# A change to a kernel

A Trainium2 kernel in raw Bass. Each change is traced through the code before it is run; then its result is given, and at the end why.

## The inputs

From the reference program:

~~~python
D_MODEL = 2048
BATCH = 1
SEQ = 256
DEPTH = 1
DEC_BATCH = 8
DEC_SEQ = 4
PAST_LEN = 1024
PAGE_SIZE = 128
D_MIX = D_MODEL
D_SSD = D_MIX // 2
SSD_HEAD_DIM = 64
SSD_HEADS = D_SSD // SSD_HEAD_DIM
SSD_GROUPS = 2
SSD_STATE = 128
SSD_CONV = 4
SSD_CHUNK = 128
CONV_DIM = D_SSD + 2 * SSD_GROUPS * SSD_STATE
D_ATT = D_MIX - D_SSD
ATT_HEAD_DIM = 128
ATT_HEADS = D_ATT // ATT_HEAD_DIM
Q_BLOCK = 128
SB_BIAS_INIT = -7.0
D_FF = 5632
FFN_CONV = 3
IN_DIM = D_SSD + CONV_DIM + SSD_HEADS + 3 * D_ATT
EPS = 1e-6
kernel_name = 'hybrid_ssd_stickbreak_convffn_step'
~~~

The reference program's inputs, by name, type and shape:

~~~text
x_prompt: float32 [1, 256, 2048]
x_sample: float32 [8, 4, 2048]
c_prompt: float32 [1, 2048]
c_sample: float32 [8, 2048]
cache_k: float32 [1, 80, 128, 8, 128]
cache_v: float32 [1, 80, 128, 8, 128]
page_table: int32 [8, 8]
state_ssm: float32 [1, 8, 16, 64, 128]
state_conv: float32 [1, 8, 3, 1536]
state_ffn_conv: float32 [1, 8, 2, 11264]
w_ada: float32 [1, 2048, 12288]
b_ada: float32 [1, 12288]
g_pre_mix: float32 [1, 2048]
g_post_mix: float32 [1, 2048]
g_pre_ffn: float32 [1, 2048]
g_post_ffn: float32 [1, 2048]
w_in: float32 [1, 2048, 5648]
conv_w: float32 [1, 4, 1536]
conv_b: float32 [1, 1536]
dt_bias: float32 [1, 16]
a_log: float32 [1, 16]
d_skip: float32 [1, 16]
g_ssd_norm: float32 [1, 1024]
sb_bias: float32 [1, 8]
w_out: float32 [1, 2048, 2048]
w_ffn_in: float32 [1, 2048, 11264]
ffn_conv_w: float32 [1, 3, 11264]
ffn_conv_b: float32 [1, 11264]
w_ffn_out: float32 [1, 5632, 2048]
~~~

## The kernel

This version passes the check below. Parts that the changes do not touch are left out, as marked.

~~~python
from contextlib import ExitStack
import concourse.bass as bass
from concourse import mybir
F32 = mybir.dt.float32
F32R = mybir.dt.float32r
I32 = mybir.dt.int32
ALU = mybir.AluOpType
ACT = mybir.ActivationFunctionType
ds = bass.ds
P = 128
SSD_CHUNK = 128
KCONV = 4
# ... lines 13 to 23 left out
        self.eng, self.sem, self.base, self.n = eng, sem, 0, 0
# ... lines 25 to 31 left out
    def link(self, ins):
        self.mark(ins)
        self.settle()
    def enter(self, i, first, per):
        self.outer, self.per = self.value(), per
# ... lines 37 to 58 left out
def hybrid_step(nc, x_prompt, x_sample, c_prompt, c_sample, cache_k, cache_v, page_table, state_ssm, state_conv,
# ... lines 60 to 63 left out
    _, SEQ, DM = x_prompt.shape
    NB, LS, _ = x_sample.shape
    TS = NB * LS
# ... lines 67 to 69 left out
    _, _, HS, PD, NS = state_ssm.shape
    DSSD = HS * PD
    SC = DSSD // P
    CD = conv_w.shape[2]
    XC = CD // P
    G = (CD - DSSD) // (2 * NS)
    GCH = SC // G
    _, NPOOL, PAGE, HA, DH = cache_k.shape
# ... lines 78 to 87 left out
    COL_DT = DSSD + CD
# ... lines 89 to 111 left out
    assert NT == 2 and TS == 32 and SEQ == 256 and PD == 64 and NS == P and DH == P and PAGE == P
    assert ZX_GROUPS == 5 and QKV_GROUPS == 6 and KC == 16 and FC % MC == 0 and G == 2 and NPG == 8
    ctx = ExitStack()
    with ctx:
        BASE = -(-nc.sbuf_base // 32) * 32
        at = lambda name, shape, off, dt=F32: nc.alloc_sbuf_tensor_at(name, shape, dt, offset=BASE + off)
        CH = T * 4
        UNIT = QC * GC * 4
        WREG = RING * UNIT
# ... lines 121 to 137 left out
        ident = keep("ident", [P, P])
# ... lines 139 to 159 left out
        D = cur[0]
# ... lines 161 to 174 left out
        hf = at("hf", [P, QC, T], D + 91648)
        wdt = at("wdt", [P, KC, HS], D + 87552)
        arow = at("arow", [P, GC], D + 89600)
        dtraw = at("dtraw", [HS, T], D + 99840)
        pages = at("pages", [P, PLACES, HA, DH], D)
        kstage = at("kstage", [P, NT + 1, DATT], 0)
        vtok = at("vtok", [P, NT + 1, DATT], D + 87552)
        kt_a, kt_b = (at(n, [P, 2, HA, P], off) for n, off in (("kt_a", WREG), ("kt_b", 22528)))
        oT = at("oT", [P, AC, T], WREG + 8192)
        pz = [at(f"pz{k}", [P, 3 * P], D + 78336 + 1536 * k) for k in range(2)]
        pa = [at(f"pa{k}", [P, 3 * P], D + 84480 + 1536 * k) for k in range(2)]
        psp = [at(f"psp{k}", [P, 3 * P], D + 33792 + 1536 * k) for k in range(2)]
        pw = [at(f"pw{k}", [P, 3 * P], D + 81408 + 1536 * k) for k in range(2)]
        o_new = at("o_new", [P, HA, TS], WREG + 25088)
        dz, da, dsp = (at(n, [P, NPG, HA, LS], WREG + 26624 + 1024 * i) for i, n in enumerate(("dz", "da", "dsp")))
        dw = at("dw", [P, 2, NPG, HA, LS], WREG + 18432)
        ccol = at("ccol", [P, 3, 27, 4], WREG + 26624)
        cout = at("cout", [27 * 4, 3, P], WREG + 26624 + 1536)
        zrow = at("zrow", [P, 2, P], WREG + 17408)
        later_pages = at("later_pages", [P, NPG, HA, LS], WREG + 21504)
        qmask = at("qmask", [P, HA * (HQ + LS)], WREG + 22528)
        orow = at("orow", [P, 2, P], D + 32768)
        sp_new = at("sp_new", [TS, HA, TS], WREG + 30848)
        xc = at("xc", [P, XC, T], D)
        xraw = at("xraw", [P, XC, T], 0)
        ctmp = at("ctmp", [P, XC, TS], 13824)
        dtT, dA_T, t1, t2, t3 = (at(n, [HS, T], 15360 + CH * i) for i, n in enumerate(("dtT", "dA_T", "t1", "t2", "t3")))
        xdt_tok = at("xdt_tok", [P, NT + 1, DSSD], D + 87552)
        xde_s = at("xde_s", [TS, DSSD], D + 26112)
        B_tok = at("B_tok", [P, NT + 1, G, NS], D + 33792)
        yoff_s = at("yoff_s", [P, SC, TS], D + 32256)
        xde = at("xde", [P, 3, DSSD], D + 46080)
# ... lines 207 to 216 stand in the diff
        hnew = at("hnew", [P, 2, SC, NS], WREG)
        eaE = at("eaE", [P, SC, P + TS], WREG + 8192)
        cbm = at("cbm", [P, G, T], WREG + 28800)
        dec, sco = ([at(f"{n}{k}", [P, 2, NT, P], off) for k, off in enumerate(o)]
                    for n, o in (("dec", (D + 22016, D + 24064)), ("sco", (WREG + 20224, WREG + 22528))))
        h1T = at("h1T", [P, DSSD], D + 46080)
        acT = at("acT", [HS, T], WREG + 31104)
        bm_s = at("bm_s", [TS, G, NS], D + 30208)
        ytmp = at("ytmp", [P, SC, P], WREG + 15616)
        rg = at("rg", [P, G, T], D + 55296)
        sq1 = at("sq1", [P, SC, T], D + 46080)
        yhi = at("yhi", [P, SC, T], D, F32R)
        ylo = at("ylo", [P, SC, T], D + SC * CH, F32R)
        mT = at("mT", [P, KC, T], D + 16 * CH)
        sq2 = at("sq2", [P, KC, T], D + 32 * CH)
        h2f = at("h2f", [P, KC, T], D + 48 * CH)
        h2hi = at("h2hi", [P, KC, T], D, F32R)
        h2lo = at("h2lo", [P, KC, T], D + 16 * CH, F32R)
        fT = at("fT", [P, KC, T], D + 32 * CH)
        UP = SEQ + KFFN - 1 + NB * (LS + KFFN - 1)
        ghi = at("ghi", [P, MC, T], D + 55296, F32R)
        glo = at("glo", [P, MC, T], D + 59904, F32R)
        fw = at("fw", [P, 4, 2, MC], D + 64512)
        ug = at("ug", [P, MC, UP], D + 73728)
        uv = at("uv", [P, MC, UP], D + 78624)
        cg = at("cg", [P, MC, UP], D + 83520)
        cv = at("cv", [P, MC, UP], D + 88416)
        pcol = at("pcol", [P, 2 * FC, 2], D + 93312)
        gt = at("gt", [P, MC, T], D + 94016)
        x2tok = at("x2tok", [P, NT + 1, DM], D)
        fcomp = at("fcomp", [P, 11, P], D + 24576)
        FREE = ring.slot[len(ring.slot) - RING - 1]
# ... lines 249 to 257 left out
        ps = ctx.enter_context(nc.psum_tensor("ps", [P, 8, 512], F32))
        def sem(name):
            return ctx.enter_context(nc.semaphore(name))
        raw_full = [sem(f"raw_full{j}") for j in range(DEPTHS[0])]
        hi_ready, lo_ready, w_used = sem("hi_ready"), sem("lo_ready"), sem("w_used")
        pair_full, pair_act, pair_dve = sem("pair_full"), sem("pair_act"), sem("pair_dve")
        ada_row, fold_full, mod_ready = sem("ada_row"), sem("fold_full"), sem("mod_ready")
        in_c, in_vec, in_ctx, in_x, in_misc = (sem(n) for n in ("in_c", "in_vec", "in_ctx", "in_x", "in_misc"))
        consts = sem("consts")
        pool_c, act_c, dve_c = sem("pool_c"), sem("act_c"), sem("dve_c")
        rows_T = sem("rows_T")
        rows_out, ctx_out = sem("rows_out"), sem("ctx_out")
        x_T, x_out = sem("x_T"), sem("x_out")
        c_ready = sem("c_ready")
        sq_ready, sum_ready, root_ready = sem("sq_ready"), sem("sum_ready"), sem("root_ready")
        xr_ready, hp_ready, hs_ready = sem("xr_ready"), sem("hp_ready"), sem("hs_ready")
        h_hi, h_lo = sem("h_hi"), sem("h_lo")
        dt_full, dt_out = sem("dt_full"), sem("dt_out")
        tok_full, ktok_out, vtok_out, tok_dma = sem("tok_full"), sem("ktok_out"), sem("vtok_out"), sem("tok_dma")
        ccol_ready, ccol_T, ccol_out, ccol_dma = sem("ccol_ready"), sem("ccol_T"), sem("ccol_out"), sem("ccol_dma")
        z_full, z_e, z_sp, tail_full, w_e, w_ready, o_full, o_out = (
            sem(n) for n in ("z_full", "z_e", "z_sp", "tail_full", "w_e", "w_ready", "o_full", "o_out"))
        z_na = sem("z_na")
        w_d = sem("w_d")
        page_full = [sem(f"page_full{j}") for j in range(PLACES)]
        kT_full, kT_act, kT_dve = sem("kT_full"), sem("kT_act"), sem("kT_dve")
        zrow_out, z_T, dn_suffix, orow_out, o_T = (sem(n) for n in ("zrow_out", "z_T", "dn_suffix", "orow_out", "o_T"))
        qb_ready, page_scored, page_summed = sem("qb_ready"), sem("page_scored"), sem("page_summed")
        dn_na, dn_e, dn_sp, dtail_full, dn_d, dn_w, do_out = (
            sem(n) for n in ("dn_na", "dn_e", "dn_sp", "dtail_full", "dn_d", "dn_w", "do_out"))
        ov_hi, ov_lo = sem("ov_hi"), sem("ov_lo")
        conv_done, silu_done = sem("conv_done"), sem("silu_done")
# ... lines 290 to 296 stand in the diff
        y_hi, y_lo = sem("y_hi"), sem("y_lo")
        x2_ready = sem("x2_ready")
        f_u, f_c, f_s, f_gt, f_hi, f_lo, f_ctx, f_col = (
            sem(n) for n in ("f_u", "f_c", "f_s", "f_gt", "f_hi", "f_lo", "f_ctx", "f_col"))
        out_dma = sem("out_dma")
        tile_full, tile_summed = sem("tile_full"), sem("tile_summed")
        gf_prompt, gf_sample, gf_T, gf_out = (sem(n) for n in ("gf_prompt", "gf_sample", "gf_T", "gf_out"))
        y_ready, y_dma = sem("y_ready"), sem("y_dma")
        fc_o = sem("fc_o")
        (dt_na, dt_act, dA_full, dA_ready, ac_full, ac_out, ac_exp, eaE_made,
         acE_full, xdt_full, xdt_out, B_full, bh_out, cbm_made, xde_made, yo_full, yo_out,
         z_silu, y_gated, ysq_ready, y_normed, f_add) = (
            sem(n) for n in ("dt_na", "dt_act", "dA_full", "dA_ready", "ac_full", "ac_out",
                             "ac_exp", "eaE_made", "acE_full", "xdt_full", "xdt_out", "B_full",
                             "bh_out", "cbm_made", "xde_made", "yo_full", "yo_out",
                             "z_silu", "y_gated", "ysq_ready", "y_normed", "f_add"))
        ysrow_out, ys_T_full = sem("ysrow_out"), sem("ys_T_full")
        ssm_dma, g1_ready, m_gained = sem("ssm_dma"), sem("g1_ready"), sem("m_gained")
        w_ada_v, w_in_v, w_out_v, w_fi_v, w_fo_v = w_ada[0], w_in[0], w_out[0], w_ffn_in[0], w_ffn_out[0]
        SH1, SC1, G1, SH2, SC2, G2 = (k * KC for k in range(6))
        V_PRE_MIX, V_POST_MIX = (0, MODC), (0, MODC + KC)
        V_PRE_FFN, V_POST_FFN = (1, 0), (1, KC)
        V_CW, V_CB, V_GS = 2 * KC, 2 * KC + KCONV * XC, 2 * KC + (KCONV + 1) * XC
        NPAGES = NB * NPG
        LAG = 13
        LAST_SLOT = NPAGES + LAG + 2
        PAGE_ORDER = [(kind, n - lag) for n in range(NPAGES + LAG) for kind, lag in (("k", 0), ("v", LAG)) if 0 <= n - lag < NPAGES]
        PAGE_PLACE = [(n if n < PLACES else n % 4) if kind == "k" else 4 + n % 4 for kind, n in PAGE_ORDER]
        OWN_BLOCK, FIRST_HEAD, EVERY = 2, 14, 6
        def place_of(kind, n):
            i = PAGE_ORDER.index((kind, n))
            return PAGE_PLACE[i], 16 * PAGE_PLACE[:i + 1].count(PAGE_PLACE[i])
# ... lines 329 to 381 left out
        def _(sp):
            pos = Place()
            def load(src):
                u = pos.u
                if ring.free[u]:
                    sp.wait_ge(w_used, ring.free[u])
                sp.dma_start(landed_at(u), src).then_inc(raw_full[ring.slot[u]], 16)
# ... lines 389 to 398 left out
                if kind == "a":
                    ada()
                else:
                    q, g = product_of(pos.g)
                    load(rows(w_in_v, q, g * GC if g < ZX_GROUPS else COL_Q + (g - ZX_GROUPS) * GC))
                    pos.g += 1
            sp.wait_ge(w_used, BEFORE_OUT)
            sp.wait_ge(in_misc, 16 * 6)
            for i, (kind, n) in enumerate(PAGE_ORDER):
                place = PAGE_PLACE[i]
                if place in PAGE_PLACE[:i]:
                    old, last = PAGE_ORDER[max(j for j in range(i) if PAGE_PLACE[j] == place)]
                    if old == "k":
                        sp.wait_ge(kT_full, 2 * (last + 1))
                    else:
                        sp.wait_ge(page_summed, last + 1)
                pg = sp.value_load(ptab[0:1, n:n + 1], min_val=0, max_val=NPOOL - 1)
                cache = cache_k if kind == "k" else cache_v
                sp.dma_start(pages[:, place], cache[0][ds(pg, 1)].rearrange("o k h d -> (o k) h d"))\
                    .then_inc(page_full[place], 16)
            sp.wait_ge(page_summed, NPAGES - 2)
            sp.wait_ge(tok_dma, 16 * 6)
            def mixing(kinds):
                for kind in kinds:
                    if kind == "a":
                        ada()
                    else:
                        q, g = product_of(pos.g)
                        load(rows(w_out_v, q, g * GC))
                        pos.g += 1
            for b in range(NB):
                if b == 2:
# ... lines 431 to 440 stand in the diff
            def fo(r):
                for n in range(RING):
                    load(w_fo_v[r * GC:(r + 1) * GC, n * GC:(n + 1) * GC].rearrange("(q p) n -> p q n", p=P))
            def round_(r, out):
                for s in range(2):
                    for j in range(RING):
                        load(rows(w_fi_v, j, r * GC + s * DFF))
                if out:
                    fo(r - 1)
            for r in range(FC // MC):
                round_(r, r > 0)
            fo(FC // MC - 1)
            for n in range(2 * NT + 2):
                t, late = divmod(n, 2)
                cols = slice(DM - GC, DM) if late else slice(0, DM - GC)
                sp.wait_ge(y_ready, n + 1)
                if t < NT:
                    sp.dma_start(y_prompt[0, t * P:(t + 1) * P, cols], x2tok[:, t, cols]).then_inc(y_dma, 16)
                else:
                    sp.dma_start(y_sample.rearrange("b t d -> (b t) d")[:, cols], x2tok[0:TS, t, cols]).then_inc(y_dma, 16)
            sp.wait_ge(y_dma, 16 * (2 * NT + 2))
        @block.gpsimd
        def _(pool):
            c = Count(pool, pool_c)
            ge, fill = ALU.is_ge, 0.0
            pool.memset(cs[:], 0.0).then_inc(consts, 1)
            for m, v in ((ident, 0.0), (fourth, 0.0), (ones, 1.0), (incl, 1.0), (later, 1.0), (cmask, 1.0), (sel, 1.0), (incl_s, 1.0),
                         (later_s, 1.0), (before_s, 1.0), (seq_of, 1.0)):
                c.mark(pool.memset(m[:], v))
            c.settle()
            def keep_where(m, pattern, base, cm):
                c.mark(pool.affine_select(out=m, in_=m, compare_op=ge, fill=fill, base=base, pattern=pattern,
                                          channel_multiplier=cm))
            c.mark(pool.affine_select(out=ident[:], in_=ident[:], compare_op=ALU.not_equal, fill=1.0, base=0,
# ... lines 475 to 483 left out
            keep_where(sel[:], [[P, SC], [1, P]], 0, -PD)
# ... lines 485 to 489 left out
            keep_where(sel[:], [[-P, SC], [-1, P]], PD - 1, PD)
# ... lines 491 to 543 left out
            pool.dma_start(ssm_prompt[0, 0].rearrange("(c a) d n -> (a d) c n", a=P // PD), hnew[:, 1]).then_inc(ssm_dma, 16)
            for b in range(NB):
                pool.wait_ge(hn_out, b + 1)
                pool.dma_start(ssm_sample[0, b].rearrange("(c a) d n -> (a d) c n", a=P // PD), hnew[:, b % 2])\
# ... lines 548 to 586 left out
        def _(pe):
            pos = Place()
            mm = nc.tensor.matmul
            def tr(out, in_, k):
                return nc.tensor.transpose(out, in_, ident[0:k, 0:k])
# ... lines 592 to 663 left out
            for k in range(KC):
                i = tr(ps[:, 1, 256 + k * NSEQ:256 + (k + 1) * NSEQ], crow[:, k * P:(k + 1) * P], NSEQ)
# ... lines 666 to 682 left out
            for k in range(KC):
                i = tr(ps[:, 0, k * TS:(k + 1) * TS], xrow[0:TS, NT, k * P:(k + 1) * P], TS)
            i.then_inc(x_T, 1)
            for n in range(4 * NT):
# ... lines 687 to 692 left out
                for m in range(4):
                    c0 = (g * 4 + m) * P
                    i = tr(ps[:, bank, m * P:(m + 1) * P], xrow[:, t, c0:c0 + P], P)
# ... lines 696 to 698 left out
            for n in range(2):
                k = P if n == 0 else 2 * KC + (KCONV + 1) * XC + SC
                i = tr(ps[:, 2, n * P:n * P + k], vrow[0:k, n, :], k)
# ... lines 702 to 723 left out
            for n in range(3):
                i = tr(ps[:, 3, n * 96:(n + 1) * 96], srow[0:96, n, :], 96)
            for n in range(4):
                i = tr(ps[:, 4, n * P:n * P + 2 * FC], vrow[0:2 * FC, 2 + n, :], 2 * FC)
            for n in range(11):
                i = tr(ps[:, (5, 6, 1)[n // 4], (n % 4) * P:(n % 4 + 1) * P], frow[:, n, :], P)
# ... lines 730 to 743 left out
            for n in range(2 * (NT + 1)):
# ... lines 745 to 748 left out
                for h in range(HA):
                    i = tr(ps[0:w, 2 * (n % 4) + h // 4, (h % 4) * P:(h % 4 + 1) * P],
# ... lines 751 to 754 left out
            for c in range(3):
                i = tr(ps[0:108, 4, c * P:(c + 1) * P], ccol[:, c].rearrange("p r g -> p (r g)"), P)
# ... lines 757 to 771 left out
            def tail(k):
                pe.wait_ge(z_sp, k + 1)
                o, sp = ps[:, 6], psp[k % 2]
# ... lines 775 to 777 left out
                else:
                    mm(o[:, 0:3 * P], later[:], sp[:], start=True, stop=True)
                    i = mm(o[:, P:2 * P], ones[:], sp[:, 2 * P:3 * P], start=False, stop=True, skip_group_check=True)
# ... lines 781 to 798 left out
            def page_T(n):
# ... lines 800 to 805 left out
                for half in range(2):
                    if 2 * n + half >= 3:
                        pe.wait_ge(*keys_out[2 * n + half - 3])
                    for j in range(4):
                        i = tr(ps[:, keys_bank(n, half), j * P:(j + 1) * P], pages[:, place, 4 * half + j, :], P)
# ... lines 811 to 824 left out
            def scores_T(f):
# ... lines 826 to 828 left out
                tr(ps[:, 3, (f % 2) * P:(f % 2 + 1) * P], zrow[:, f % 2, :], P).then_inc(z_T, 1)
# ... lines 830 to 852 left out
            def sums_T(b, n):
# ... lines 854 to 857 left out
                for half in range(2):
                    i = tr(ps[:, 5, half * P:(half + 1) * P], orow[:, half, :], P)
                i.then_inc(o_T, 1)
            def step_rows():
                pe.wait_ge(zrow_out, NPAGES // 4)
                pe.wait_ge(dt_na, 2)
                for t in range(NT + 1):
                    w = P if t < NT else TS
                    tr(ps[0:w, 2, t * HS:(t + 1) * HS], dA_T[:, t * P:t * P + w], HS)
                    i = tr(ps[0:w, 2, P + t * HS:P + (t + 1) * HS], dtT[:, t * P:t * P + w], HS)
# ... lines 868 to 878 left out
            def x_rows(t):
# ... lines 880 to 886 left out
                for c in range(SC):
                    i = tr(ps[0:w, bank + c // 4, (c % 4) * P:(c % 4 + 1) * P], xc[:, c, t * P:t * P + w], P)
                i.then_inc(xdt_full, 1)
            def b_times_c():
                pe.wait_ge(dn_d, NB)
                pe.wait_ge(ac_exp, 1)
                for g in range(G):
                    for t in range(NT + 1):
                        w = P if t < NT else TS
                        i = mm(ps[0:w, 3 - g, t * P:t * P + w], xc[:, SC + g, t * P:t * P + w],
                               xc[:, SC + G + g, t * P:t * P + w], start=True, stop=True)
                i.then_inc(B_full, 1)
            def b_rows():
                pe.wait_ge(xdt_out, 2)
                for t in range(NT + 1):
                    w = P if t < NT else TS
                    for g in range(G):
                        i = tr(ps[0:w, 6 + t // 2, (t % 2) * G * NS + g * NS:(t % 2) * G * NS + (g + 1) * NS],
# ... lines 905 to 944 left out
            def first_state():
                pe.wait_ge(bh_out, 1)
                pe.wait_ge(xde_made, 1)
                for g in range(G):
                    i = mm(ps[:, 6 + g, :], B_tok[:, 0, g, :], xde[:, 0, g * GCH * P:(g + 1) * GCH * P], start=True, stop=True)
# ... lines 950 to 965 left out
            def y_diag(c):
# ... lines 967 to 969 left out
                for t in range(NT):
                    for a in range(2):
                        h = 2 * c + a
                        i = mm(ps[a * PD:(a + 1) * PD, 2 + c % 2, t * P:(t + 1) * P], xdt_tok[:, t, h * PD:(h + 1) * PD],
                               sco[c % 2][:, a, t, :], start=True, stop=True)
                i.then_inc(yd_full, 1)
            def y_samples():
                pe.wait_ge(sco_ready, 5)
                for c in range(SC):
                    for a in range(2):
                        h = 2 * c + a
                        i = mm(ps[a * PD:(a + 1) * PD, 1, c * TS:(c + 1) * TS], xdt_tok[0:TS, NT, h * PD:(h + 1) * PD],
                               sco_s[:, h, :], start=True, stop=True)
                i.then_inc(yd_full, 1)
            decay_sums(0)
            decay_sums(1)
            sample_sums()
            first_state()
            for c in range(SC):
                if c + 2 < SC:
                    decay_sums(c + 2)
                y_diag(c)
                if c == 1:
                    decays_of(6, range(0, 3))
                    decays_of(7, range(3, 6))
                if c == 3:
                    pe.wait_ge(eaE_made, 1)
                    decays_of(6, range(6, SC))
            y_samples()
            pe.wait_ge(eaE_made, 3)
            for c in range(SC):
                i = mm(ps[:, 4 + c // 4, (c % 4) * P:(c % 4 + 1) * P], h1T[:, c * P:(c + 1) * P],
                       xc[:, SC + G + c // GCH, P:2 * P], start=True, stop=True)
            i.then_inc(yo_full, 1)
            for c in range(SC):
                o = ps[:, 6 + c // 4, (c % 4) * P:(c % 4 + 1) * P]
                mm(o, xde[:, 1, c * P:(c + 1) * P], B_tok[:, 0, c // GCH, :], start=True, stop=False)
                i = mm(o, xde[:, 2, c * P:(c + 1) * P], B_tok[:, 1, c // GCH, :], start=False, stop=True)
            i.then_inc(yo_full, 1)
# ... lines 1009 to 1019 stand in the diff
                pe.wait_ge(bm_ready, b + 2)
                if b:
                    pe.wait_ge(hn_out, b)
                for c in range(SC):
                    i = mm(ps[:, 2 + c // 4, (c % 4) * P:(c % 4 + 1) * P], xde_s[:, c * P:(c + 1) * P],
                           bm_s[:, c // GCH, :], start=True, stop=True)
                i.then_inc(hn_full, 1)
                if b + 1 < NB:
# ... lines 1028 to 1039 stand in the diff
            for kind in OUTPUT:
                if kind == "a":
                    if pos.ada == FIRST + MIXER.count("a"):
                        pe.wait_ge(root_ready, 1 + G)
                    ada()
                else:
                    n = pos.g - QUARTERS * PROJ_GROUPS
                    if n == 2 * OUT_GROUPS:
                        pe.wait_ge(y_lo, 1)
                    product(lambda k: (yhi[:, k, :], ylo[:, k, :]) if k < SC else (ohi[:, k - SC, :], olo[:, k - SC, :]))
                    if n == 0:
                        pe.wait_ge(ysq_ready, 1)
                        for g in range(G):
                            sums(sq1, range(g * GCH, (g + 1) * GCH), 6 + g)
            fold()
            pe.wait_ge(pair_dve, ALL_DVE)
            norm_sums(sq2)
            norm_sums(sq2)
            def by_rows(bank0, xs, first, last):
                u, g = pos.u, pos.g
                low, high = low_of(u), high_of(g)
                pe.wait_ge(lo_ready, g + 1)
                for q in range(QC):
                    if q % 2 == 0:
                        pe.wait_ge(h_lo, 4 + q // 2 + 1)
                    xh, xl = xs(q)
                    for m in range(MC):
                        o, cols = ps[:, bank0 + m, 0:T], slice(m * P, (m + 1) * P)
                        mm(o, high[:, q, cols], xh, start=(q == 0), stop=False)
                        mm(o, high[:, q, cols], xl, start=False, stop=False)
                        i = mm(o, low[:, q, cols], xh, start=False, stop=False)
                i.then_inc(w_used, 1)
# ... lines 1072 to 1120 left out
            def x2_rows(n):
# ... lines 1122 to 1125 left out
                for m in range(4):
                    i = tr(ps[0:w, 3 + n % 2, m * P:(m + 1) * P], xT[:, 4 * g + m, t * P:t * P + w], P)
                i.then_inc(x_T, 1)
            def gf_rows(k):
# ... lines 1130 to 1133 left out
                for t in range(NT + 1):
                    w = P if t < NT else TS
                    i = tr(ps[0:w, 5 + t, (k % 4) * P:(k % 4 + 1) * P], gf[:, k % 4, t * P:t * P + w], P)
                i.then_inc(gf_T, 1)
            def conv_rows():
                pe.wait_ge(f_col, 2 * ROUNDS + 1)
                pe.wait_ge(f_add, ADDED)
                for n in range(11):
                    i = tr(ps[:, 5 + n // 4, (n % 4) * P:(n % 4 + 1) * P], fcomp[:, n, :], P)
                i.then_inc(rows_T, 1)
                for r in range(2):
                    i = tr(ps[0:2 * FC, 4, r * P:(r + 1) * P], pcol[:, :, r], P)
# ... lines 1146 to 1167 left out
        def _(act):
# ... lines 1169 to 1197 left out
            def modulate(f, hi_, shift, part):
# ... lines 1199 to 1208 left out
                fn(hi_[:, p % 2] if f is h_quarter else hi_[:, part], f, ACT.Copy).then_inc(h_hi, 1)
                modulated[0] = n
            def hi():
# ... lines 1212 to 1218 left out
                fn(high_of(g), landed_at(u), ACT.Copy).then_inc(hi_ready, 1)
                pos.g += 1
            for g in range(4):
                act.wait_ge(x_T, g + 2)
                fn(xT[:, 4 * g:4 * g + 4, 0:P], ps[:, 1 + g, :].rearrange("p (m w) -> p m w", m=4), ACT.Copy).then_inc(x_out, 1)
# ... lines 1224 to 1231 left out
            for half in range(2):
                i = fn(ctxT[:].rearrange("p (g c) r -> p c r g", c=11)[:, 4 * half:4 * half + 4],
                       ps[:, 5 + half, :].rearrange("p (c r g) -> p c r g", c=4, g=8), ACT.Copy)
            i.then_inc(ctx_out, 1)
            def from_psum(dst, n, i):
# ... lines 1237 to 1241 left out
                fn(dst, ps[:, 2 * (p % 3):2 * (p % 3) + 2, 0:T], ACT.Copy).then_inc(pair_act, 1)
# ... lines 1243 to 1257 left out
            for t in range(NT + 1):
# ... lines 1259 to 1261 left out
                fn(kstage[0:w, t].rearrange("p (b x) -> p b x", b=2), ps[0:w, 2 * (n % 4):2 * (n % 4) + 2, :], ACT.Copy)\
                    .then_inc(ktok_out, 1)
            act.wait_ge(ccol_T, 1)
            fn(cout[:], ps[0:108, 4, 0:3 * P].rearrange("p (c f) -> p c f", c=3), ACT.Copy).then_inc(ccol_out, 1)
# ... lines 1266 to 1277 left out
            def attended(k):
                act.wait_ge(o_full, k + 1)
                dst = o_new[:].rearrange("p h t -> p (h t)") if k == 0 else oT[:, k - 1, 0:SEQ]
                fn(dst, ps[:, 5, 0:SEQ], ACT.Copy).then_inc(o_out, 1)
            def k_half(n, half):
# ... lines 1283 to 1285 left out
                fn(keys_of(n)[:, 4 * half:4 * half + 4, :], ps[:, keys_bank(n, half), :].rearrange("p (h x) -> p h x", h=4), ACT.Copy)\
# ... lines 1287 to 1305 left out
            def rows_of_scores(f):
# ... lines 1307 to 1309 left out
                fn(zrow[:, f % 2, :], ps[:, 2, 0:P], ACT.Copy).then_inc(zrow_out, 1)
            def rows_of_sums(b):
# ... lines 1312 to 1314 left out
                fn(orow[:].rearrange("p b x -> p (b x)"), ps[:, 4, 0:2 * P], ACT.Copy).then_inc(orow_out, 1)
            for n in range(LAST_SLOT):
# ... lines 1317 to 1347 left out
                if n == NPAGES + 8:
                    act.wait_ge(B_full, 2)
                    fn(B_tok[:, 0:2], ps[:, 6, :].rearrange("p (t g n) -> p t g n", t=2, g=G), ACT.Copy)
                    fn(B_tok[0:TS, 2], ps[0:TS, 7, 0:G * NS].rearrange("p (g n) -> p g n", g=G), ACT.Copy).then_inc(bh_out, 1)
                    act.wait_ge(o_out, HA + 1)
                    fn(ohi[:, :, 0:SEQ], oT[:, :, 0:SEQ], ACT.Copy).then_inc(ov_hi, 1)
            act.wait_ge(do_out, NB)
            fn(ohi[:, :, SEQ:T], oT[:, :, SEQ:T], ACT.Copy).then_inc(ov_hi, 1)
            def decays_out(k, bank, chunks):
                act.wait_ge(acE_full, k)
                fn(eaE[:, chunks, :], ps[:, bank, 0:(chunks.stop - chunks.start) * (P + TS)].rearrange("p (c x) -> p c x", x=P + TS),
                   ACT.Exp).then_inc(eaE_made, 1)
            for k in range(SC):
                act.wait_ge(seg_full, k + 1 + (k >= 2))
                if k >= 2:
                    act.wait_ge(sco_ready, k - 1 + (k >= 6))
                fn(dec[k % 2][:].rearrange("p a t i -> p (a t i)"), ps[:, 4 * (k % 2), :], ACT.Exp).then_inc(dec_ready, 1)
                if k == 1:
                    act.wait_ge(seg_full, 3)
                    fn(sco_s[:].rearrange("p h i -> p (h i)"), ps[0:TS, 1, :], ACT.Exp).then_inc(dec_ready, 1)
                    act.wait_ge(yo_full, 1)
                    fn(h1T[:].rearrange("p (g x) -> p g x", g=G), ps[:, 6:8, :], ACT.Copy).then_inc(bh_out, 1)
                if k == 3:
                    act.wait_ge(ov_lo, 2)
                    decays_out(1, 6, slice(0, 3))
                    decays_out(2, 7, slice(3, 6))
                if k == 5:
                    decays_out(3, 6, slice(6, SC))
            fn(proj[:, ZP:ZP + SC, :], proj[:, ZP:ZP + SC, :], ACT.Silu).then_inc(z_silu, 1)
            for b in range(NB):
                act.wait_ge(h0T_full, b + 1)
                if b >= 2:
                    act.wait_ge(ys_full, b - 1)
                fn(h0T[b % 2][:].rearrange("p (b x) -> p b x", b=2), ps[:, 0:2, :], ACT.Copy).then_inc(h0T_out, 1)
                if b in (1, 3):
# ... lines 1383 to 1389 stand in the diff
                for g in range(G):
                    root(6 + g, rg[:, g], GCH * P)
            def high_y():
                act.wait_ge(y_normed, 1)
                for k in range(SC):
                    i = fn(yhi[:, k, :], yT[:, k, :], ACT.Copy, scale=vecT[:, 1, V_GS + k:V_GS + k + 1])
                i.then_inc(y_hi, 1)
            def branch_part(p):
                square(sq2, mT, parts=(p,))
                act.wait_ge(g1_ready, 1)
                act.wait_ge(sq_ready, 4 + p + 1)
                for k in range(4 * p, 4 * p + 4):
                    i = fn(mT[:, k, 0:SEQ], mT[:, k, 0:SEQ], ACT.Copy, scale=gainT[:, k, 0:1])
                i.then_inc(m_gained, 1)
            for n in range(QUARTERS * PROJ_GROUPS, QUARTERS * (PROJ_GROUPS + OUT_GROUPS)):
                q, g = product_of(n)
                if q == 2:
                    for i in range(2):
                        from_psum(mT[:, MC * g + 2 * i:MC * g + 2 * i + 2, :], n, i)
                if pos.g < QUARTERS * (PROJ_GROUPS + OUT_GROUPS):
                    hi()
                if n == QUARTERS * PROJ_GROUPS:
                    roots()
                if n == QUARTERS * PROJ_GROUPS + 1:
                    high_y()
                if q == 1 and g:
                    act.wait_ge(*evacuated(2 * n - 1))
                    branch_part(g - 1)
            act.wait_ge(pair_dve, ALL_DVE)
            branch_part(3)
            hi()
            root(4, rT[:], 32 * DM, 2)
# ... lines 1422 to 1428 left out
            def high_g(r):
# ... lines 1430 to 1432 left out
                fn(ghi[:], gt[:], ACT.Copy).then_inc(f_hi, 1)
            def out_of_psum(r, s):
# ... lines 1435 to 1438 left out
                fn(u[:, :, 2:2 + SEQ], ps[:, 4 * s:4 * s + 4, 0:SEQ], ACT.Copy)
                fn(u[:, :, SEQ + 2:UP].rearrange("p m (b t) -> p m b t", b=NB)[:, :, :, 2:2 + LS],
                   ps[:, 4 * s:4 * s + 4, SEQ:T].rearrange("p m (b t) -> p m b t", b=NB), ACT.Copy).then_inc(f_u, 1)
# ... lines 1442 to 1470 left out
            fn(ghi2[:], gt[:], ACT.Copy).then_inc(f_hi, 1)
# ... lines 1472 to 1474 left out
            def rows_of_x2(n):
# ... lines 1476 to 1478 left out
                fn(x2tok[0:w, t, g * GC:(g + 1) * GC], ps[0:w, 3 + n % 2, :], ACT.Copy).then_inc(x_out, 1)
            def tile(k):
# ... lines 1481 to 1486 left out
                fn(gf[:, k % 4, 0:SEQ], fT[:, k, 0:SEQ], ACT.Copy, scale=gainT[:, k, 0:1]).then_inc(gf_prompt, 1)
            def rows_of_gf(g):
                act.wait_ge(gf_T, 4 * g + 4)
                fn(gtok[:, 1, g * GC:(g + 1) * GC], ps[:, 6, :], ACT.Copy).then_inc(gf_out, 1)
            for j in range(KC):
                if j == 1:
                    act.wait_ge(rows_T, 5)
                    fn(fstage[:, 0:8].rearrange("p (b c) f -> p b (c f)", b=2), ps[:, 5:7, :], ACT.Copy)
                    fn(fstage[:, 8:11].rearrange("p c f -> p (c f)"), ps[:, 7, 0:3 * P], ACT.Copy).then_inc(fc_o, 1)
                    fn(fpstage[:].rearrange("p r f -> p (r f)"), ps[0:2 * FC, 4, 0:2 * P], ACT.Copy).then_inc(fc_o, 1)
                if j == 4:
# ... lines 1498 to 1500 left out
                    fn(high_of(pos.g), landed_at(u), ACT.Copy).then_inc(hi_ready, 1)
# ... lines 1502 to 1511 left out
        def _(dve):
            pos = Place()
            c = Count(dve, dve_c)
            tt, ts, stt, cp = dve.tensor_tensor, dve.tensor_scalar, dve.scalar_tensor_tensor, dve.tensor_copy
# ... lines 1516 to 1553 left out
            def gain(scale, g, plus):
                vec = vecT[:, g[0], g[1]:g[1] + KC].unsqueeze(2).to_broadcast([P, KC, NSEQ])
                return stt(gainT[:], modT[:, scale:scale + KC, :], plus, vec, ADD, MUL)
            def per_seq(m, chunks=KC):
                return m[:, :, 1:NSEQ].unsqueeze(3).to_broadcast([P, chunks, NB, LS])
            def quarter(p, meanwhile=lambda: None):
# ... lines 1560 to 1562 left out
                c.link(stt(gainT[:, part], modT[:, SC1 + 4 * p:SC1 + 4 * p + 4, :], 1.0, vec, ADD, MUL))
# ... lines 1564 to 1687 left out
            def z_of(k):
# ... lines 1689 to 1698 left out
                stt(a, z, -1.0, z, MUL, MIN).then_inc(z_na, 1)
            def softplus(k):
                z, sp = extent(pz[k % 2], k), extent(psp[k % 2], k)
                dve.wait_ge(z_e, k + 1)
                c.link(stt(sp, z, 0.0, extent(pa[k % 2], k), MAX, ADD))
                c.link(tt(z, z, sp, SUB))
                if k == 0:
                    tt(sp_new[:], h_t(sp), mask_s, MUL).then_inc(z_sp, 1)
                else:
                    tt(edges(sp), edges(sp), edges(cmask[:]), MUL).then_inc(z_sp, 1)
# ... lines 1709 to 1727 left out
            def dt_raw():
                c.link(ts(t1[:], dtraw[:], dtb[:], None, ADD))
                stt(t2[:], t1[:], -1.0, t1[:], MUL, MIN).then_inc(dt_na, 1)
            def dt_soft(part):
# ... lines 1732 to 1746 left out
                c.link(stt(dtT[:], t1[:], 0.0, dtT[:], MAX, ADD))
                ts(dA_T[:], dtT[:], nega[:], None, MUL).then_inc(dt_na, 1)
            def conv_prompt_part(xs):
# ... lines 1750 to 1752 left out
                for d in range(1, KCONV):
                    for x in xs:
                        i = stt(xraw[:, x, d:SEQ], proj[:, XP + x, 0:SEQ - d], cw(KCONV - 1 - d, x), xraw[:, x, d:SEQ], MUL, ADD)
# ... lines 1756 to 1778 left out
            def softplus_pages(b):
                dve.wait_ge(dn_e, b + 1)
                stt(flat(dsp), flat(dz), 0.0, flat(da), MAX, ADD).then_inc(dn_sp, 1)
# ... lines 1782 to 1788 left out
            def scored(b):
# ... lines 1790 to 1792 left out
                c.link(stt(flat(dz), ps[:, 3, 0:NPG * HQ], SCALE, flat(zbias), MUL, ADD))
                stt(flat(da), flat(dz), -1.0, flat(dz), MUL, MIN).then_inc(dn_na, 1)
# ... lines 1795 to 1798 left out
            heads = lambda a: a.rearrange("p (h d) -> p h d", d=PD)
            def state_inputs():
                dve.wait_ge(dA_ready, 1)
                for t in range(NT + 1):
                    w, bank = P if t < NT else TS, (0, 6, 0)[t]
                    dve.wait_ge(xdt_full, t + 1)
                    tt(heads(xdt_tok[0:w, t]), ps[0:w, bank:bank + 2, :].rearrange("p b (h d) -> p (b h) d", d=PD),
                       dt_tok[0:w, t, :].unsqueeze(2).to_broadcast([w, HS, PD]), MUL).then_inc(xdt_out, 1)
                dve.wait_ge(B_full, 1)
                for g in range(G):
# ... lines 1809 to 1818 left out
                for n, t in ((0, 0), (1, 0), (2, 1)):
                    i = tt(heads(xde[:, n]), heads(xdt_tok[:, t]), dend_tok[:, n, :].unsqueeze(2).to_broadcast([P, HS, PD]), MUL)
# ... lines 1821 to 1872 left out
            tt(heads(xde_s[:]), heads(xdt_tok[0:TS, NT]), dend_tok[0:TS, 3, :].unsqueeze(2).to_broadcast([TS, HS, PD]), MUL)\
                .then_inc(xde_made, 1)
            def weigh(k):
                dve.wait_ge(dec_ready, k + 1 + (k >= 2))
                if k >= 2:
                    dve.wait_ge(yd_full, k - 1)
                pair = lambda a: a.rearrange("p a t i -> p a (t i)")
                tt(pair(sco[k % 2][:]), pair(dec[k % 2][:]), cbm[:, k // GCH, 0:SEQ].unsqueeze(1).to_broadcast([P, 2, SEQ]), MUL)\
                    .then_inc(sco_ready, 1)
            def weigh_samples():
                dve.wait_ge(dec_ready, 3)
                groups = sco_s[:].rearrange("p (g h) i -> p g h i", g=G)
                tt(groups, groups, cbm[0:TS, :, SEQ:T].unsqueeze(2).to_broadcast([TS, G, HS // G, TS]), MUL).then_inc(sco_ready, 1)
            def diag_out(k):
                dve.wait_ge(yd_full, k + 1)
                stt(yT[:, k, 0:SEQ], xc[:, k, 0:SEQ], dskE[:, k:k + 1], ps[:, 2 + k % 2, 0:SEQ], MUL, ADD).then_inc(yd_out, 1)
# ... lines 1889 to 1893 left out
                if k:
                    diag_out(k - 1)
                if k == 3:
                    weigh_samples()
                if k == 4:
                    c.mark(tt(yT[:, :, SEQ:T], xc[:, 0:SC, SEQ:T], dskE[:].unsqueeze(2).to_broadcast([P, SC, TS]), MUL))
            diag_out(SC - 1)
            dve.wait_ge(yd_full, SC + 1)
            c.settle()
            tt(yT[:, :, SEQ:T], yT[:, :, SEQ:T], ps[:, 1, 0:SC * TS].rearrange("p (c x) -> p c x", c=SC), ADD).then_inc(yd_out, 1)
            dve.wait_ge(yd_out, SC + 1)
            dve.wait_ge(yo_full, 2)
            dve.wait_ge(eaE_made, 3)
            c.link(tt(ytmp[:], eaE[:, :, 0:P], ps[:, 4:6, :].rearrange("p b (c x) -> p (b c) x", c=4), MUL))
            tt(yT[:, :, P:2 * P], yT[:, :, P:2 * P], ytmp[:], ADD).then_inc(yo_out, 1)
            dve.wait_ge(yo_full, 3)
            cp(hnew[:, 1].rearrange("p (b c) n -> p b (c n)", b=2), ps[:, 6:8, :]).then_inc(yo_out, 1)
            c.link(dve.memset(c_own[:], 0.0))
            for b in range(NB):
                i = cp(c_own[:, b, :, b * LS:(b + 1) * LS], xc[:, SC + G:SC + 2 * G, SEQ + b * LS:SEQ + (b + 1) * LS])
            i.then_inc(bm_ready, 1)
            def mask_b(b):
                ts(bm_s[:].rearrange("p g n -> p (g n)"), B_tok[0:TS, NT].rearrange("p g n -> p (g n)"),
                   seq_of[:, b:b + 1], None, MUL).then_inc(bm_ready, 1)
            mask_b(0)
            for b in range(NB):
                dve.wait_ge(hn_full, b + 1)
                if b + 1 < NB:
                    mask_b(b + 1)
                if b == 1:
                    dve.wait_ge(ssm_dma, 16)
                if b >= 2:
# ... lines 1926 to 1938 stand in the diff
            dve.wait_ge(y_gated, 1)
            for g in range(G):
                i = normed(yT[:, g * GCH:(g + 1) * GCH], yT[:, g * GCH:(g + 1) * GCH], rg[:, g], GCH)
            i.then_inc(y_normed, 1)
            def branch_samples(p):
                part = slice(4 * p, 4 * p + 4)
                dve.wait_ge(g1_ready, 1)
                dve.wait_ge(sq_ready, 4 + p + 1)
                c.mark(tt(smp(mT)[:, part], smp(mT)[:, part], per_seq(gainT)[:, part], MUL))
            def sums_of_rows(n):
                dve.wait_ge(sum_ready, n)
                cp(rT[:], ps[:, 5, 0:T]).then_inc(rows_out, 1)
            def low_y():
                dve.wait_ge(y_normed, 1)
                dve.wait_ge(y_hi, 1)
                for k in range(SC):
                    i = stt(ylo[:, k, :], yT[:, k, :], vecT[:, 1, V_GS + k:V_GS + k + 1], yhi[:, k, :].bitcast(F32), MUL, SUB)
                i.then_inc(y_lo, 1)
            n, a = QUARTERS * PROJ_GROUPS, FIRST + MIXER.count("a")
            for kind in OUTPUT:
                if kind == "a":
                    ada(a)
                    a += 1
                else:
                    q, g = product_of(n)
                    if n == QUARTERS * PROJ_GROUPS + 2 * OUT_GROUPS:
                        gain(G1, V_POST_MIX, 0.0).then_inc(g1_ready, 1)
                    if q != 2:
                        for i in range(2):
                            from_psum(mT[:, MC * g + 2 * i:MC * g + 2 * i + 2, :], n, i)
                    if pos.g < QUARTERS * (PROJ_GROUPS + OUT_GROUPS):
                        lo()
# ... lines 1971 to 1993 left out
            def conv(r, s):
# ... lines 1995 to 2001 left out
                for k in range(MC):
                    i = stt(o[:, k, 0:W], u[:, k, 1:1 + W], fw[:, 2, s, k:k + 1], o[:, k, 0:W], MUL, ADD)
                c.link(i)
                for k in range(MC):
                    i = stt(o[:, k, 0:W], u[:, k, 0:W], fw[:, 1, s, k:k + 1], o[:, k, 0:W], MUL, ADD)
# ... lines 2007 to 2094 left out
            for t in range(NT + 1):
# ... lines 2096 to 2098 left out
                stt(early, gtok[0:w, t, :], r, early, MUL, ADD).then_inc(y_ready, 1)
                stt(late, ps[0:w, 5 + t, :], r, late, MUL, ADD).then_inc(y_ready, 1)
_INS = ['x_prompt', 'x_sample', 'c_prompt', 'c_sample', 'cache_k', 'cache_v', 'page_table', 'state_ssm', 'state_conv',
# ... lines 2102 to 2122 left out
~~~

## The check

Each version is built for the chip and then run in the instruction-level simulator with its race detector on. The run must end, and the outputs must be finite and agree with the reference within bounds. A version can fail by a data race, a semaphore race, a deadlock, NaN or inf, wrong values, a read of memory that it has not written, or a refusal by the build. The simulator fills memory that was never written with NaN and refuses most reads of bytes that still belong to an earlier tile. The race detector takes semaphore waits and drains, with what follows from them, as order. Queue order serves between TensorE's matmuls and transposes, except in the row-tile case below; on another engine it does not order a compute instruction's write after an earlier compute instruction's read, whatever the distance. It also counts as data races, when nothing orders them, two engines on one PSUM bank and 32-partition quadrant, reads included; two matmuls from different row tiles of one tiling mode into one bank and quadrant; and two Pool instructions in which different Q7 cores both read or both write the same 16 partitions, the cores being counted from each operand's start partition. A wait on an engine's compute instruction covers its earlier compute instructions. Most reads of SBUF or PSUM bytes last written under another tensor's name are refused, padding included.

## Change 1, to the kernel above

~~~diff
--- before.py
+++ after.py
@@ -207,10 +207,10 @@
         yT = at("yT", [P, SC, T], D + 59904)
         ohi = at("ohi", [P, AC, T], D + 69120, F32R)
         olo = at("olo", [P, AC, T], D + 78336, F32R)
-        h0 = at("h0", [P, 2, SC, NS], D + 13824)
+        h0 = at("h0", [P, 3, SC, NS], D + 13824)
         h0T = [at(f"h0T{k}", [P, DSSD], off) for k, off in enumerate((D + 91648, D + 87552))]
         c_own = at("c_own", [P, NB, G, TS], WREG + 13312)
-        ysrow = at("ysrow", [TS, DSSD], D + 55296)
+        ysrow = at("ysrow", [G * TS, DSSD // G], D + 55296)
         steps = [at(f"steps{k}", [P, 2, NT, P], WREG + 2048 * k) for k in range(2)]
         steps_s = at("steps_s", [TS, HS, TS], WREG + 4096)
         sco_s = at("sco_s", [TS, HS, TS], WREG + 24576)
@@ -290,7 +290,7 @@
         g2 = sem("g2")
         seg_full, steps_ready, dec_ready, sco_ready, yd_full, yd_out = (
             sem(n) for n in ("seg_full", "steps_ready", "dec_ready", "sco_ready", "yd_full", "yd_out"))
-        h0_full = [sem(f"h0_full{j}") for j in range(2)]
+        h0_full = [sem(f"h0_full{j}") for j in range(3)]
         h0T_full, h0T_out, bm_ready, hn_full, hn_out, ys_full = (
             sem(n) for n in ("h0T_full", "h0T_out", "bm_ready", "hn_full", "hn_out", "ys_full"))
         hn_dma = [sem(f"hn_dma{j}") for j in range(2)]
@@ -431,10 +431,12 @@
                     sp.wait_ge(silu_done, 1)
                     sp.wait_ge(dA_full, 1)
                     mixing(OUTPUT[:EARLY])
-                if b >= 2:
-                    sp.wait_ge(hn_out, b - 1)
-                sp.dma_start(h0[:, b % 2], state_ssm[0, b].rearrange("(c a) d n -> (a d) c n", a=P // PD))\
-                    .then_inc(h0_full[b % 2], 16)
+                if b == 2:
+                    sp.wait_ge(yd_full, SC + 1)
+                if b >= 3:
+                    sp.wait_ge(hn_out, b - 2)
+                sp.dma_start(h0[:, b % 3], state_ssm[0, b].rearrange("(c a) d n -> (a d) c n", a=P // PD))\
+                    .then_inc(h0_full[b % 3], 16)
             for half in range(2):
                 sp.wait_ge(hn_dma[half], 16 * (NB // 2))
             mixing(OUTPUT[EARLY:])
@@ -1009,11 +1011,11 @@
             pe.wait_ge(yd_out, SC + 1)
             pe.wait_ge(yo_out, 2)
             def state_T(b):
-                pe.wait_ge(h0_full[b % 2], 16 * (b // 2 + 1))
+                pe.wait_ge(h0_full[b % 3], 16 * (b // 3 + 1))
                 if b:
                     pe.wait_ge(h0T_out, b)
                 for c in range(SC):
-                    i = tr(ps[:, c // 4, (c % 4) * P:(c % 4 + 1) * P], h0[:, b % 2, c, :], P)
+                    i = tr(ps[:, c // 4, (c % 4) * P:(c % 4 + 1) * P], h0[:, b % 3, c, :], P)
                 i.then_inc(h0T_full, 1)
             state_T(0)
             for b in range(NB):
@@ -1028,12 +1030,14 @@
                     state_T(b + 1)
                 pe.wait_ge(h0T_out, b + 1)
                 for g in range(G):
-                    i = mm(ps[0:TS, 4 + g, :], c_own[:, b, g, :], h0T[b % 2][:, g * GCH * P:(g + 1) * GCH * P],
+                    i = mm(ps[32 * g:32 * g + TS, 4 + g, :], c_own[:, b, g, :], h0T[b % 2][:, g * GCH * P:(g + 1) * GCH * P],
                            start=(b == 0), stop=(b == NB - 1), skip_group_check=True)
                 i.then_inc(ys_full, 1)
             pe.wait_ge(ysrow_out, 1)
             for c in range(SC):
-                i = mm(ps[:, 0, c * TS:(c + 1) * TS], ysrow[:, c * P:(c + 1) * P], ident[0:TS, 0:TS], start=True, stop=True)
+                g = c // GCH
+                i = mm(ps[:, g, (c % GCH) * TS:(c % GCH + 1) * TS], ysrow[g * TS:(g + 1) * TS, (c % GCH) * P:(c % GCH + 1) * P],
+                       ident[g * TS:(g + 1) * TS, g * TS:(g + 1) * TS], start=True, stop=True)
             i.then_inc(ys_T_full, 1)
             pe.wait_ge(hn_out, NB)
             pe.wait_ge(ov_lo, 2)
@@ -1383,7 +1387,9 @@
                     act.wait_ge(yo_out, 1)
                     hi()
             act.wait_ge(ys_full, NB)
-            fn(ysrow[:].rearrange("p (g x) -> p g x", g=G), ps[0:TS, 4:6, :], ACT.Copy).then_inc(ysrow_out, 1)
+            for g in range(G):
+                i = fn(ysrow[g * TS:(g + 1) * TS, :], ps[g * TS:(g + 1) * TS, 4 + g, :], ACT.Copy)
+            i.then_inc(ysrow_out, 1)
             act.wait_ge(y_gated, 1)
             fn(sq1[:], yT[:], ACT.Square).then_inc(ysq_ready, 1)
             def roots():
@@ -1926,13 +1932,13 @@
                     dve.wait_ge(hn_dma[b % 2], 16 * (b // 2))
                 for k in range(SC):
                     last_token = P + b * LS + LS - 1
-                    i = stt(hnew[:, b % 2, k, :], h0[:, b % 2, k, :], eaE[:, k, last_token:last_token + 1],
+                    i = stt(hnew[:, b % 2, k, :], h0[:, b % 3, k, :], eaE[:, k, last_token:last_token + 1],
                             ps[:, 2 + k // 4, (k % 4) * P:(k % 4 + 1) * P], MUL, ADD)
                 i.then_inc(hn_out, 1)
                 if b in (2, 4):
                     lo()
             dve.wait_ge(ys_T_full, 1)
-            c.link(tt(yoff_s[:], eaE[:, :, P:P + TS], ps[:, 0, 0:SC * TS].rearrange("p (c x) -> p c x", c=SC), MUL))
+            c.link(tt(yoff_s[:].rearrange("p (g c) x -> p g c x", g=G), eaE[:, :, P:P + TS].rearrange("p (g c) x -> p g c x", g=G), ps[:, 0:G, 0:GCH * TS].rearrange("p g (c x) -> p g c x", c=GCH), MUL))
             c.link(tt(yT[:, :, SEQ:T], yT[:, :, SEQ:T], yoff_s[:], ADD))
             dve.wait_ge(z_silu, 1)
             tt(yT[:], yT[:], proj[:, ZP:ZP + SC, :], MUL).then_inc(y_gated, 1)
~~~

### Trace

1. Hunks.
- `h0` grows from 2 to 3 slots at D + 13824.
- `ysrow` goes from [32, 1024] to [64, 512] at D + 55296.
- `h0_full` becomes three semaphores.
- SP: slot `b % 3`, a new wait `yd_full >= SC + 1` at b == 2, and `hn_out >= b - 2` from b = 3 in place of `hn_out >= b - 1` from b = 2.
- PE `state_T`: slot and count modulo 3.
- PE `ys` matmuls: output on partitions 32g..32g+31 of bank 4 + g.
- PE back-transposes: operands start at partition 32g, output to bank g.
- ACT: two copies into `ysrow`.
- DVE: `h0[:, b % 3]`, and `yoff_s` read from banks 0 and 1.

Constants: SC = 8, GCH = 4, NS = 128, TS = 32, NB = 8, T = 288 (CH = 1152; `ohi` - `yT` = 9216 = 8 x 1152 agrees).

2. Bytes of `h0`. One slot is 8 x 128 x 4 = 4096 bytes. Slot 0 is D+13824..17920, slot 1 is 17920..22016, the new slot 2 is 22016..26112. `xc` ends at 12 x 1152 = 13824. `dec[0]` is 2 x 2 x 128 x 4 = 2048 bytes at 22016..24064, `dec[1]` 24064..26112. `xde_s` starts at 26112 and is untouched. Slot 2 covers exactly `dec[0]` and `dec[1]`, and also part of `pages` and, later, `ylo`.

3. Is the first DMA into slot 2 (b = 2) ordered after every access of `dec`? SP waits `yd_full >= 9`. The increments are eight `y_diag` and then `y_samples`, all on PE matmuls, so 9 is the last one.
- Readers: DVE `weigh(k)` reads `dec[k % 2]` and increments `sco_ready`. The waits of `y_diag` (967 to 969) are left out, and so is the call of `weigh` (1889 to 1893). `y_diag(c)` reads `sco[c % 2]`, which `weigh(c)` writes in the same instruction that reads `dec`. The data link from `weigh(7)` to `y_diag(7)` is unchanged by the diff.
- With that link, `weigh(7)` is complete before `yd_full` reaches 8, and a wait on it covers `weigh(6)`, the last reader of `dec[0]`.
- Writers: `weigh(7)` waits `dec_ready >= 7 + 1 + 1 = 9`. ACT increments eight times for `dec` and once for `sco_s`, so 9 is the last write.
- `pages`: the last value page is summed by PE in the slot loop, before `decay_sums(0)` in its program, so `yd_full >= 9` covers it.
The new wait therefore closes the overwrite, resting on one unprinted but unchanged wait.

4. Name rule. Nothing reads `dec` after k = 7. `h0[:, 2]` is written whole by the DMA before `state_T(2)`, which waits `h0_full[2] >= 16`. `ylo` spans D+9216..18432 and stops short of slot 2. Later users of 22016..26112 (`mT` from D+18432) come after `pe.wait_ge(hn_out, NB)`, which covers the last DVE read of `h0`.

5. Can the new SP wait hang? At b == 2 SP has issued `mixing(OUTPUT[:EARLY])` and then waits for `yd_full >= 9`. The PE block up to `y_samples` needs neither `h0` nor any later SP load. Formerly SP waited there for `hn_out >= 1`, which lies after `pe.wait_ge(yd_out, SC + 1)`, so the new wait is met earlier than the old one. No cycle.

6. Slot reuse and counts.
- b = 0, 1, 2: slots 0, 1, 2, PE waits 16.
- b = 3: slot 0, SP waits `hn_out >= 1`, PE waits 32.
- b = 5: slot 2, `hn_out >= 3`, 32.
- b = 7: slot 1, `hn_out >= 5` (sequence 4 used slot 1), 48.
Readers of the slot of b - 3 are the DVE `stt` ops, covered by `hn_out`, and `state_T(b - 3)`. PE issues `state_T(b-3)` before the `hn_full` matmuls of trip b - 3, DVE waits `hn_full >= b - 2`, then increments `hn_out`, so the transposes are covered. A second DMA on one semaphore is issued only after PE passed the wait on the first, so 16 and 32 are unambiguous. DVE's read of the slot follows the DMA through `h0_full`, PE, `hn_full`.

7. `ys` matmuls. g = 0 writes partitions 0..31 of bank 4, g = 1 partitions 32..63 of bank 5. `c_own[:, b, g, :]` is [128, 32], the moving operand [128, 512]; the output is 512 fp32, one bank. The Trainium skill, TensorE page, states that the column tile comes from the output's start partition at 0/32/64/96, so 32 is allowed. `start=(b == 0)` clears bank 5 in quadrant 1, the quadrant where trips 1 to 7 add. No other matmul writes banks 4 or 5 in the loop. The earlier reader of `ps[:, 4:6]` is the `ytmp` product, covered on all partitions by `pe.wait_ge(yo_out, 2)`.

8. ACT copies. Input `ps[32g:32g+32, 4+g, :]` is [32, 512], output `ysrow[32g:32g+32, :]` is [32, 512], same partitions. Both follow `ys_full >= 8`. The increment sits on the second, and a wait on it covers the first. `ysrow` shrinks to 2048 bytes, on partitions 0..63; `rg` shares the offset and is written in `roots()`, after `y_gated`, which follows `ys_T_full`. Every byte PE reads is written under the name `ysrow`.

9. Back-transposes. c = 0: `ps[:, 0, 0:32]`, `ysrow[0:32, 0:128]`, `ident[0:32, 0:32]`. c = 4: `ps[:, 1, 0:32]`, `ysrow[32:64, 0:128]`, `ident[32:64, 32:64]`. c = 7: `ps[:, 1, 96:128]`, `ysrow[32:64, 384:512]`. Both operands start at partition 32 for g = 1, and that block of `ident` is an identity. Do two row tiles share a bank? Row tile 0 writes bank 0 only, row tile 32 bank 1 only. The Trainium skill, PSUM page, forbids different row tiles only within one bank. Repeated `start=True` clears bits, not data, and nothing accumulates here.

10. Bank 1 is newly written at this point. Its last reader is ACT's copy of `ps[:, 0:2, :]` for b = 7, covered by `pe.wait_ge(h0T_out, b + 1)` = 8. The last full-array writes, `state_T(7)`, completed before that copy.

11. Bank 1 is newly read by DVE after `ys_T_full`. Can the next PE write to bank 1 overtake it? PE next waits `hn_out >= 8` and `ov_lo >= 2`, neither of which covers the `yoff_s` read, which comes after the last `hn_out` increment. `product` and `ada` are left out, with their waits. `from_psum` shows banks `2*(p%3)` and the one after used as a pair, so banks 0 and 1 go together. The old read of bank 0 had the same position. For q != 2 DVE evacuates the pairs after this read in its program, and `lo()` runs twice early. Which pair the first product takes, and what it waits on, is not printed. The printed pairing gives no schedule in which bank 1 is written while bank 0 is spared, but this point stays partly open.

12. Values. All three views are [128, 2, 4, 32]: chunk c = 4g + c' matches bank g, column 32c'. Only one input is in PSUM, and columns 0..127 of both banks were written in step 9.

13. Weighing. No fault is certain on the printed lines. The riskiest new access is the DMA into `h0[:, 2]` over `dec`, closed by `sp.wait_ge(yd_full, SC + 1)`. Next comes the DVE read of bank 1 against unprinted PE writers, then a refusal of partition-32 fp32 tiles, which the tile-position rule allows. The forecast is a pass; a data race is the likeliest alternative.

Verdict before the run: it passes the check (chance of passing: 77 in 100).

### Result

The version passed the check. It also gave the right result on a Trainium2 chip.

## Why change 1 passed

A near version failed with a data race:

~~~text
PsumBankConflict: PSUM bank conflict (core 0): PE WRITE(ps) and the earlier PE WRITE(ps) both use PSUM bank 0, partitions 0-31, and nothing orders them: the earlier instruction is PE instruction #4614 and engine PE is only synchronized with PE instructions through #4610. PSUM collision: two Tensor Engine matmuls from different row tiles (stationary operands at SBUF partitions 0 and 32, tiling mode 32x128) write the same PSUM bank quadrant (partitions 0-127 and 0-127) without ordering. The PE array runs different row tiles of one tiling mode concurrently; on trn2 this is NRT error 1004 (PSUM_COLLISION) at 4 or more fp32 columns per matmul and silently wrong sums at 1-2 columns.
[cut]
~~~

From that version to this one:

~~~diff
--- before.py
+++ after.py
@@ -1037,5 +1037,5 @@
             for c in range(SC):
                 g = c // GCH
-                i = mm(ps[:, 0, c * TS:(c + 1) * TS], ysrow[g * TS:(g + 1) * TS, (c % GCH) * P:(c % GCH + 1) * P],
+                i = mm(ps[:, g, (c % GCH) * TS:(c % GCH + 1) * TS], ysrow[g * TS:(g + 1) * TS, (c % GCH) * P:(c % GCH + 1) * P],
                        ident[g * TS:(g + 1) * TS, g * TS:(g + 1) * TS], start=True, stop=True)
             i.then_inc(ys_T_full, 1)
@@ -1939,5 +1939,5 @@
                     lo()
             dve.wait_ge(ys_T_full, 1)
-            c.link(tt(yoff_s[:], eaE[:, :, P:P + TS], ps[:, 0, 0:SC * TS].rearrange("p (c x) -> p c x", c=SC), MUL))
+            c.link(tt(yoff_s[:].rearrange("p (g c) x -> p g c x", g=G), eaE[:, :, P:P + TS].rearrange("p (g c) x -> p g c x", g=G), ps[:, 0:G, 0:GCH * TS].rearrange("p g (c x) -> p g c x", c=GCH), MUL))
             c.link(tt(yT[:, :, SEQ:T], yT[:, :, SEQ:T], yoff_s[:], ADD))
             dve.wait_ge(z_silu, 1)
~~~

The easiest place to break was the back-transposes, because `ysrow` now holds group g on partitions 32g..32g+31. For c = 0..3 the stationary operand starts at partition 0, for c = 4..7 at partition 32, so one loop mixes two row tiles.

The deciding rule stands in the Trainium skill, PSUM page, and the message agrees with it: different row tiles of one tiling mode must not write one PSUM bank and 32-partition quadrant without ordering, and queue order does not give it. The near version wrote `ps[:, 0, c * TS:(c + 1) * TS]` for all eight chunks. Columns were disjoint, but the bank was shared. The message names bank 0 and stationary operands at partitions 0 and 32; #4614 is likely one of the partition-0 matmuls. In the kernel before the change the same output was safe because `ysrow[:, ...]` always started at partition 0.

The passing line `ps[:, g, (c % GCH) * TS:(c % GCH + 1) * TS]` gives each row tile its own bank, and `ps[:, 0:G, 0:GCH * TS]` moves the DVE read to match. `pe.wait_ge(h0T_out, b + 1)` at 8 frees bank 1.

The other risk, `h0[:, 2]` over `dec` (D + 22016 to D + 26112), is closed by `sp.wait_ge(yd_full, SC + 1)`; no run of a version without it is shown.

The trace in hindsight. Step 9 decided it: it put row tile 0 in bank 0 and row tile 32 in bank 1, the point on which the near version failed. One point of step 2 is false: `ylo` is not in slot 2, since it spans D+9216 to D+18432 and slot 2 starts at D+22016, as step 4 itself says; the verdict does not rest on it. Step 3 rested on left-out lines: the waits of `y_diag`, the call of `weigh` and PE's slot loop. Step 5 took the needs of PE's earlier block without printed lines; XC = 12 in step 2 agrees with the printed `CONV_DIM` (1536) and `XC = CD // P`. Step 11 left open whether an unprinted PE write to bank 1 could overtake the `yoff_s` read; the race detector found none. The build accepted the partition-32 fp32 operands, which settles the refusal doubt in step 13.

To carry over. When a change moves matmul operands to different start partitions (0 and 32) in one tiling mode, check that each row tile writes its own PSUM bank or 32-partition quadrant, or is ordered by a wait or an explicit drain, since disjoint columns and queue order do not suffice; then check the readers and earlier users of the newly used bank.
